# A change to a kernel

A Trainium2 kernel in Tile. Each change is traced through the code before it is run; then its result is given, and at the end why.

## The inputs

From the reference program:

~~~python
D_MODEL = 1024
BATCH = 1
SEQ = 256
DEPTH = 2
CHUNK = 64
Q_BLOCK = 128
ROPE_THETA = 10000.0
EPS = 1e-6
A_HEADS = 4
A_HEAD_DIM = 64
A_WIDTH = A_HEADS * 2 * A_HEAD_DIM
B_HEADS = 8
B_HEAD_DIM = 64
B_WIDTH = B_HEADS * B_HEAD_DIM
IDX_HEADS = 4
IDX_DIM = 64
TOPK_MAX = 256
C_HEADS = 8
C_HEAD_DIM = 64
C_WIDTH = C_HEADS * C_HEAD_DIM
C_LEFT_CHUNKS = 8
REL_CLIP = 256
N_EXPERTS = 16
N_GROUPS = 4
EXPERTS_PER_GROUP = N_EXPERTS // N_GROUPS
TOP_K = 2
D_FF_EXPERT = 512
N_BRANCHES = 3
IN_SIZES = (
    A_WIDTH, A_WIDTH, A_WIDTH,
    B_WIDTH, B_HEAD_DIM, B_HEAD_DIM,
    IDX_HEADS * IDX_DIM, IDX_DIM, IDX_HEADS,
    C_WIDTH, C_WIDTH, C_WIDTH,
    N_BRANCHES * D_MODEL,
)
IN_COLS = sum(IN_SIZES)
kernel_name = "hybrid_gated_diff_dsa_chunkband_grouped_moe"
~~~

The reference program's inputs, by name, type and shape:

~~~text
x: float32 [1, 256, 1024]
c: float32 [1, 1024]
positions: int32 [1, 256]
norm1_g: float32 [2, 1024]
norm2_g: float32 [2, 1024]
w_mod: float32 [2, 1024, 6144]
b_mod: float32 [2, 6144]
w_in: float32 [2, 1024, 7108]
lambda_q1: float32 [2, 64]
lambda_k1: float32 [2, 64]
lambda_q2: float32 [2, 64]
lambda_k2: float32 [2, 64]
a_norm_g: float32 [2, 128]
c_rel_bias: float32 [2, 8, 513]
w_branch_a: float32 [2, 512, 1024]
w_branch_b: float32 [2, 512, 1024]
w_branch_c: float32 [2, 512, 1024]
w_out: float32 [2, 1024, 1024]
router_w: float32 [1024, 16]
router_b: float32 [16]
exp_w1: float32 [2, 16, 1024, 512]
exp_w3: float32 [2, 16, 1024, 512]
exp_w2: float32 [2, 16, 512, 1024]
final_g: float32 [1024]
~~~

## The kernel

This version passes the check below. Parts that the changes do not touch are left out, as marked.

~~~python
import math
from contextlib import ExitStack
import numpy as np
import concourse.bass as bass
import concourse.tile as tile
from concourse import mybir
from concourse.masks import make_identity
F32 = mybir.dt.float32
F32R = mybir.dt.float32r
BF16 = mybir.dt.bfloat16
I32 = mybir.dt.int32
AF = mybir.ActivationFunctionType
ALU = mybir.AluOpType
AX = mybir.AxisListType
PSUM = bass.MemoryType.PSUM
SP = mybir.EngineType.SP
L = 2
D = 1024
T = 256
KT = D // 128
NE = 16
FF = 512
EPS = 1e-6
NEG = -1.0e30
PICKED = -3.0e30
TWO_PI = 2.0 * math.pi
PI_A, PI_B, PI_C = 6.28125, 1.9350051879882812e-3, 3.01991598195675e-7
ROUND = 12582912.0
PI_SAFE = 3.1415925
COLS = {
# ... lines 31 to 34 left out
}
def _pack(parts):
    at, o = {}, 0
    for n, w in parts:
        at[n] = (o, o + w)
        o += w
    return at, o
SM, SM_W = _pack((("bmod", 96), ("n1", 16), ("n2", 16), ("fg", 8), ("rb", 16), ("ag", 2), ("rw", 128)))
EARLY, EARLY_W = _pack((("c", 8), ("inv", 32), ("lq", 256), ("lk", 256)))
N_DENSE = 3
HEAVY = list(range(3, 8))
HEAVY_W = [-(-(2 * T // (i + 1)) // 8) * 8 for i in HEAVY]
HEAVY_OFF = [sum(HEAVY_W[:j]) for j in range(len(HEAVY))]
HEAVY_GROUPS = [[0, 1], [2, 3, 4]]
LIGHT_OFF = sum(HEAVY_W)
LIGHT0 = 8
SLOTS = LIGHT_OFF + 64 * (NE - LIGHT0)
SEQ = ["D0", "L0", "H0", "H1", "L1", "D1", "H2", "L2", "H3", "D2", "H4", "L3"]
ORDER = ["gB0", "bi", "bq", "aq", "ak", "av", "cq", "ck", "cv", "gB1", "gA0", "gA1"]
RAW_BUFS = 6
RAW_EXTRA = 1
HALF_BUFS = 4
NEAR = 6
MOD_PLAN = [{3: (0, 4), 5: (0, 5), 7: (0, 6), 9: (0, 7), 11: (0, 8), 13: (0, 9), 15: (1, 0), 17: (1, 1)},
            {3: (1, 6), 5: (1, 7), 7: (1, 8), 9: (1, 9)}]
ROUTE_MODS = [[(1, 2), (1, 3), (0, 10), (0, 11)], [(1, 10), (1, 11)]]
EDGE_MODS = [4, 5]
FILL_A = 2
def expert_steps():
    steps, prev, rest = [], None, []
    for name in SEQ:
        outs = rest
        if prev is not None:
            outs = outs + [("out", prev, x) for x in range(3 if prev[0] == "D" else 5)]
        for x in range(4):
            steps.append(("in", name, x))
            n = 2 if x == 0 and rest else 1
            steps += outs[:n]
            outs = outs[n:]
        prev, rest = name, outs
    return steps + rest + [("out", prev, x) for x in range(3 if prev[0] == "D" else 5)]
class Unit:
    __slots__ = ("src", "n", "key", "tile", "slot", "halves", "block")
    def __init__(self, key, src, n=512, block=None):
        self.key, self.src, self.n, self.block = key, src, n, block
        self.tile, self.slot, self.halves = None, None, None
class Kernel:
    def __init__(self, ctx, tc, a):
        self.ctx, self.tc, self.a = ctx, tc, a
        self.nc = tc.nc
        self.g = ctx.enter_context(tc.tile_pool(name="g", bufs=1))
        self.ring = ctx.enter_context(tc.tile_pool(name="ring", bufs=1))
        self.ps = ctx.enter_context(tc.tile_pool(name="ps", bufs=1, space=PSUM))
        self.stream, self.issued = [], 0
        self.slots = [f"raw{i}" for i in range(RAW_BUFS)]
        self.e = None
        self.preps = []
        self.prep_at = 0
        self.ready = set()
        self.n_names = 0
    def nm(self, s):
        self.n_names += 1
        return f"{s}{self.n_names}"
    def psum(self, tag):
        return self.ps.tile([128, 512], F32, tag=tag, name=self.nm(tag), bufs={"mm": 3, "t": 2, "y": 3}[tag])
    def t(self, pool, shape, dt, tag, bufs=1):
        return pool.tile(shape, dt, tag=tag, name=self.nm(tag), bufs=bufs)
    def add(self, key, src, n=512, block=None, split=True):
        u = Unit(key, src, n, block)
        self.stream.append(u)
        if split:
            self.preps.append(u)
    def pump(self):
        while self.issued < len(self.stream):
            u = self.stream[self.issued]
            if u.block is not None and u.block not in self.ready:
                return
            fits = [x for x in self.slots if x[0] == "r" or u.block is not None]
            if not fits:
                return
            u.slot = fits[0]
            self.slots.remove(u.slot)
            u.tile = self.t(self.ring if u.slot[0] == "r" else self.e, [128, 4, 512], F32, u.slot)
            self.nc.sync.dma_start(u.tile[:, :, :u.n], u.src())
            self.issued += 1
    def raw(self, key):
        for u in self.stream:
            if u.key == key:
                assert u.tile is not None, key
                return u
        raise KeyError(key)
    def release(self, u):
        if u.slot[0] == "r" or self.e is not None:
            self.slots.append(u.slot)
        self.pump()
    def prep_one(self):
# ... lines 131 to 140 left out
        hi = self.t(self.ring, [128, 2, 512], F32R, "hi", HALF_BUFS)
        lo = self.t(self.ring, [128, 2, 512], F32R, "lo", HALF_BUFS)
# ... lines 143 to 148 left out
        return True
    def split_to(self, u, h, ahead=2):
        want = 2 * self.preps.index(u) + h
        ahead = min(ahead, 2 * len(self.preps) - 1 - want)
        while self.prep_at <= want:
            assert self.prep_one(), u.key
        near = self.stream.index(u) + NEAR
        while self.prep_at <= want + ahead and self.stream.index(self.preps[self.prep_at // 2]) <= near:
            if not self.prep_one():
                break
        return u.halves[h]
    def prologue(self):
        nc, g, a = self.nc, self.g, self.a
        t = self.t
        tmp = self.tc.tile_pool(name="pro", bufs=1)
# ... lines 164 to 168 left out
        S = {k: self.sm[:, o:e] for k, (o, e) in SM.items()}
# ... lines 170 to 173 left out
        self.xT = t(g, [128, KT, T], F32, "xT")
# ... lines 175 to 178 left out
        self.ones = t(g, [128, 128], F32, "ones")
# ... lines 180 to 200 left out
        cs = t(pro, [128, 8], F32, "cs")
# ... lines 202 to 241 left out
        tmp.__exit__(None, None, None)
        self.mod = [t(g, [128, 6, 8], F32, f"mod{l}") for l in range(L)]
        self.scale = [[t(g, [128, 8], F32, f"sc{l}{j}") for j in range(2)] for l in range(L)]
    def mod_matmul(self, l, c):
        nc = self.nc
        acc = self.psum("mm")
        for h in range(2):
            u = self.raw(("mod", l, c, h))
            for q in range(4):
                nc.tensor.matmul(acc[32 * q:32 * q + 32], self.cact[:, 4 * h + q, :], u.tile[:, q, :],
                                 start=(h == 0), stop=(h == 1), tile_position=(0, 32 * q), skip_group_check=True)
            self.release(u)
        sb = self.t(self.g, [128, 512], F32, "modsb", 2)
        nc.scalar.copy(sb, acc)
        return sb
    def mod_finish(self, l, c, sb):
        nc = self.nc
        tp = self.psum("t")
        for b in range(4):
            nc.tensor.transpose(tp[:, 128 * b:128 * b + 128], sb[:, 128 * b:128 * b + 128], self.ident)
        j, k0 = divmod(4 * c, 8)
        out = self.mod[l][:, j, k0:k0 + 4]
        nc.vector.tensor_reduce(out, tp.rearrange("p (b q r) -> p b q r", b=4, q=4)[:, :, :, 0], axis=AX.X, op=ALU.add)
        o = SM["bmod"][0] + 48 * l + 4 * c
        nc.vector.tensor_add(out, out, self.sm[:, o:o + 4])
        if j in (1, 4):
            o = SM["n1" if j == 1 else "n2"][0] + 8 * l + k0
            nc.vector.scalar_tensor_tensor(self.scale[l][j // 4][:, k0:k0 + 4], out, 1.0, self.sm[:, o:o + 4],
                                           op0=ALU.add, op1=ALU.mult)
    def mod_chunk(self, l, c):
        self.mod_finish(l, c, self.mod_matmul(l, c))
    def table(self, func):
        self.nc.scalar.activation(self.junk, self.eps, func)
    def sum_squares(self, acc, k, router=False):
        nc = self.nc
        for tt in range(2 if router else 0):
            nc.tensor.matmul(acc[:, 17 * tt:17 * tt + 16], self.xT[:, k, 128 * tt:128 * tt + 128], self.srw[:, k],
                             start=(k == 0 and tt == 0), stop=(k == KT - 1), skip_group_check=True)
        sq = self.t(self.g, [128, T], F32, "uv", 2)
        nc.scalar.activation(sq, self.xT[:, k], AF.Square)
        for tt in range(2):
            nc.tensor.matmul(acc[:, 17 * tt + 16:17 * tt + 17], sq[:, 128 * tt:128 * tt + 128], self.ones[:, 0:1],
                             start=(k == 0 and tt == 0 and not router), stop=(k == KT - 1), skip_group_check=True)
    def rstd(self, acc):
        nc = self.nc
        r = self.t(self.g, [128, 2], F32, "rst")
        nc.scalar.activation(r, acc[:, :34].rearrange("p (a e) -> p a e", a=2)[:, :, 16], AF.Sqrt, bias=self.eps,
                             scale=1.0 / D)
        nc.vector.reciprocal(r, r)
        return r
    def spread(self, r):
        nc = self.nc
        std = self.t(self.g, [128, T], F32, "std")
        for tt in range(2):
            nc.vector.tensor_scalar(std[:, 128 * tt:128 * tt + 128], self.ident, r[:, tt:tt + 1], None, op0=ALU.mult)
        ps = self.psum("t")
        nc.tensor.matmul(ps[:, :T], self.ones, std, start=True, stop=True)
        return ps[:, :T]
    def router_terms(self, l):
        nc = self.nc
        rw = self.S["rw"].rearrange("p (k e) -> p k e", k=KT)
        self.srw = self.t(self.g, [128, KT, 16], F32, "srw")
        nc.vector.tensor_tensor(self.srw, rw, self.scale[l][1].unsqueeze(2).to_broadcast([128, KT, 16]), op=ALU.mult)
        srs = self.t(self.g, [128, T], F32, "uv", 2)[:, :128]
        nc.vector.tensor_tensor(srs.rearrange("p (k e) -> p k e", k=KT), rw, self.mod[l][:, 3].unsqueeze(2).to_broadcast([128, KT, 16]), op=ALU.mult)
        tp = self.psum("t")
        nc.tensor.matmul(tp[:, :128], self.ones, srs, start=True, stop=True)
        self.cst = self.t(self.g, [128, 16], F32, "cst")
        nc.vector.tensor_reduce(self.cst, tp[:, :128].rearrange("p (k e) -> p e k", k=KT), axis=AX.X, op=ALU.add)
    def modulate(self, rstd, scale, shift):
        nc = self.nc
        self.uh = self.t(self.g, [128, KT, T], F32R, "uh")
        self.ul = self.t(self.g, [128, KT, T], F32R, "ul")
        low = None
        for k in range(KT):
            v = self.t(self.g, [128, T], F32, "uv", 2)
            nc.vector.scalar_tensor_tensor(v, self.xT[:, k], scale[:, k:k + 1], rstd, op0=ALU.mult, op1=ALU.mult)
            sh = shift[:, k:k + 1]
            nc.scalar.activation(self.uh[:, k], v, AF.Identity, bias=sh)
            if low is not None:
                self.low_part(*low)
            low = (k, v, sh)
            if k == KT - 1:
                self.low_part(*low)
            if k % 2:
                yield
    def u_parts(self):
        return [[x[:, k] for k in range(KT)] for x in (self.uh, self.ul)]
    def low_part(self, k, v, sh):
        self.nc.vector.scalar_tensor_tensor(self.ul[:, k], v, sh, self.uh[:, k].bitcast(F32), op0=ALU.add,
                                            op1=ALU.subtract)
    def by_token(self, key, outs):
        nc = self.nc
        for h in range(2):
            u = self.raw((*key, h))
            for q in range(2):
                hi, lo = self.split_to(u, q)
                for tt in range(2):
                    o = outs[tt][:, :u.n]
                    for k in range(2):
                        kk = 4 * h + 2 * q + k
                        uh = self.uh[:, kk, 128 * tt:128 * tt + 128]
                        ul = self.ul[:, kk, 128 * tt:128 * tt + 128]
                        nc.tensor.matmul(o, uh, hi[:, k, :u.n], start=(kk == 0), stop=False)
                        nc.tensor.matmul(o, uh, lo[:, k, :u.n], start=False, stop=False)
                        nc.tensor.matmul(o, ul, hi[:, k, :u.n], start=False, stop=(kk == 7))
            yield
    def by_channel(self, key, outs, mh, ml):
        nc = self.nc
        for h in range(2):
            u = self.raw((*key, h))
            for q in range(2):
                hi, lo = self.split_to(u, q)
                for b in range(4):
                    o = outs[b // 2][:, T * (b % 2):T * (b % 2) + T]
                    cs = slice(128 * b, 128 * b + 128)
                    for k in range(2):
                        kk = 4 * h + 2 * q + k
                        nc.tensor.matmul(o, hi[:, k, cs], mh[kk], start=(kk == 0 and b % 2 == 0), stop=False,
                                         skip_group_check=True)
                        nc.tensor.matmul(o, hi[:, k, cs], ml[kk], start=False, stop=False, skip_group_check=True)
                        nc.tensor.matmul(o, lo[:, k, cs], mh[kk], start=False, stop=(kk == 7),
                                         skip_group_check=True)
            yield
    def rope(self, ps, tt, n):
        nc = self.nc
        nh = n // 64
        r = self.t(self.w, [128, 512], F32, "rope", 2)
        s = self.t(self.w, [128, 512], F32, "rope_s", 1)
        v = ps[:, :n].rearrange("p (h e) -> p h e", e=64)
        rv = r[:, :n].rearrange("p (h e) -> p h e", e=64)
        sv = s[:, :n].rearrange("p (h e) -> p h e", e=64)
        nc.vector.tensor_mul(rv, v, self.cos[:, tt].unsqueeze(1).to_broadcast([128, nh, 64]))
        nc.vector.tensor_mul(sv[:, :, 0:32], v[:, :, 32:64],
                             self.sin[:, tt, 0:32].unsqueeze(1).to_broadcast([128, nh, 32]))
        nc.vector.tensor_mul(sv[:, :, 32:64], v[:, :, 0:32],
                             self.sin[:, tt, 32:64].unsqueeze(1).to_broadcast([128, nh, 32]))
        return r, s
    def to_channels(self, r, dst, tt):
        nc = self.nc
        tp = self.psum("t")
        for b in range(4):
            nc.tensor.transpose(tp[:, 128 * b:128 * b + 128], r[:, 128 * b:128 * b + 128], self.ident)
        nc.scalar.copy(dst[:, :, 128 * tt:128 * tt + 128], tp.rearrange("p (b q) -> p b q", b=4))
    def post_rope(self, outs):
        rs = []
        for tt in range(2):
            r, s = self.rope(outs[tt], tt, 512)
            self.nc.vector.tensor_add(r, r, s)
            rs.append(r)
        return rs
    def post_bi(self, outs):
        nc = self.nc
        self.vB = self.t(self.w, [128, 2, 64], F32, "vB")
# ... lines 396 to 417 left out
    def hide(self, v, qt):
        nk = 256 if qt else 128
        self.nc.vector.memset(v[0:64, :, nk - 64:nk], NEG)
    def pick(self, qt):
        nc = self.nc
        nk = 256 if qt else 128
        s = self.scores(qt, self.qkB, (1, 2), self.qkB, lambda b: 3)
        rel = self.t(self.w, [128, 2, 512], F32, "p", 2)
        for r in range(2):
            nc.scalar.activation(rel[:, r, :2 * nk], s[r][:, :2 * nk], AF.Relu)
        sc = self.t(self.w, [128, T], F32, f"sc{qt}")
        for h in range(4):
            v = rel[:, h % 2, nk * (h // 2):nk * (h // 2) + nk]
            w = self.iw[:, qt, h:h + 1]
            if h == 0:
                nc.vector.tensor_scalar(sc[:, :nk], v, w, None, op0=ALU.mult)
            else:
                nc.vector.scalar_tensor_tensor(sc[:, :nk], v, w, sc[:, :nk], op0=ALU.mult, op1=ALU.add)
        self.hide(sc[:, :nk].unsqueeze(1), qt)
        self.sc[qt] = sc
    def top(self, qt, rounds):
        nc = self.nc
        nk = 256 if qt else 128
        sc = self.sc[qt][:, :nk]
        for _ in range(rounds):
            m8 = self.t(self.w, [128, 8], F32, "m8", 2)
            nc.vector.max(m8, sc)
            nc.vector.match_replace(sc, m8, sc, PICKED)
    def top_mask(self, qt):
        nk = 256 if qt else 128
        sc = self.sc[qt][:, :nk]
        self.nc.vector.tensor_scalar(sc, sc, 0.5 * (NEG + PICKED), NEG, op0=ALU.is_gt, op1=ALU.mult)
# ... lines 450 to 532 left out
        nc.scalar.activation(rs, self.ssA, AF.Sqrt, bias=self.eps, scale=1.0 / 128.0)
# ... lines 534 to 538 left out
    def turn_a(self):
# ... lines 540 to 542 left out
        for qt in range(2):
# ... lines 544 to 549 left out
            nc.vector.scalar_tensor_tensor(yl[:, :, qs], tv, g, yh[:, :, qs].bitcast(F32), op0=ALU.mult,
                                           op1=ALU.subtract)
    def branch(self, br, c, first, last):
        nc = self.nc
        u = self.raw(("br", self.l, br, c))
        yh, yl = self.y[br]
        halves = [self.split_to(u, 0, 3), self.split_to(u, 1)]
        for d in range(2):
            o = self.psum("mm")
            for e in range(2):
                oo = o[:, T * e:T * e + T]
                cs = slice(128 * (2 * d + e), 128 * (2 * d + e) + 128)
                for b in range(4):
                    hi, lo = halves[b // 2]
                    nc.tensor.matmul(oo, hi[:, b % 2, cs], yh[:, b], start=(b == 0), stop=False)
                    nc.tensor.matmul(oo, hi[:, b % 2, cs], yl[:, b], start=False, stop=False)
                    nc.tensor.matmul(oo, lo[:, b % 2, cs], yh[:, b], start=False, stop=(b == 3))
            ks = slice(4 * c + 2 * d, 4 * c + 2 * d + 2)
            gate = self.sg[br][:, ks]
            nc.vector.tensor_mul(gate, gate, o.rearrange("p (e t) -> p e t", e=2))
            if not first:
                m = self.sg[self.acc][:, ks]
                nc.vector.tensor_add(m, m, gate)
                if last:
                    nc.scalar.copy(self.mh[c][:, 2 * d:2 * d + 2], m)
                    nc.vector.tensor_sub(self.ml[c][:, 2 * d:2 * d + 2], m, self.mh[c][:, 2 * d:2 * d + 2].bitcast(F32))
    def mixers(self, l):
        nc, a = self.nc, self.a
        self.l = l
        w = self.w
        self.sc, self.y, self.sg = {}, {}, {}
        t = self.t
        after = {}
        def at(step, fn):
            after.setdefault(step, []).append(fn)
        order = ORDER
        step_of = {c: 2 * i for i, c in enumerate(order)}
        held = {}
        self.ssA = t(w, [128, 2, 4], F32, "ssA")
        def post(c):
            outs = held[c]
            if c == "bi":
                held["r_bi"] = self.post_bi(outs)
            elif c in ("bq", "aq", "ak"):
                held["r_" + c] = self.post_rope(outs)
            elif c in ("av", "cv"):
                v = t(w, [128, 2, 512], F32, "v")
                setattr(self, "v" + c[0].upper(), v)
                for tt in range(2):
                    nc.scalar.copy(v[:, tt], outs[tt])
            elif c in ("cq", "ck"):
                v = t(w, [128, 4, T], F32, c[1], 2 if c[1] == "q" else 1)
                setattr(self, c[1] + "C", v)
                for d in range(2):
                    nc.scalar.copy(v[:, 2 * d:2 * d + 2], outs[d].rearrange("p (e t) -> p e t", e=2))
            else:
                br, i = c[1], int(c[2])
                if i == 0:
                    self.sg[br] = t(w, [128, KT, T], F32, "sg", 2)
                for d in range(2):
                    k = 4 * i + 2 * d
                    nc.scalar.copy(self.sg[br][:, k:k + 2], outs[d].rearrange("p (e t) -> p e t", e=2))
        def flip(c):
            if c == "bi":
                dst = self.qkB = t(w, [128, 4, T], F32, "qkB")
            else:
                dst = t(w, [128, 4, T], F32, c[1], 2 if c[1] == "q" else 1)
                setattr(self, c[1] + c[0].upper(), dst)
            for tt in range(2):
                self.to_channels(held["r_" + c][tt], dst, tt)
        def new_y(br):
            self.y[br] = (t(w, [128, 4, T], F32R, "yh", 3), t(w, [128, 4, T], F32R, "yl", 3))
        for c in ("bi", "bq", "aq", "ak"):
            at(step_of[c] + 2, lambda c=c: flip(c))
        at(5, lambda: self.pick(1))
        at(5, lambda: self.pick(0))
        at(6, lambda: self.top(1, 4))
        at(7, lambda: self.top(1, 4))
        at(7, lambda: self.top(0, 4))
        at(8, lambda: self.top(0, 4))
        at(8, lambda: (self.top_mask(0), self.top_mask(1)))
        state = {}
        def job(name, br, qt, blocks, s0):
            def first():
                q = {"A": lambda: self.qA, "B": lambda: self.qB, "C": lambda: self.qC}[br]()
                k = {"A": lambda: self.kA, "B": lambda: self.qkB, "C": lambda: self.kC}[br]()
                s = self.scores(qt, q, blocks, k, (lambda b: 0) if br == "B" else (lambda b: b))
                state[name] = self.softmax(br, qt, blocks, s)
            at(s0 + 2, lambda: state.__setitem__(name, self.turn(br, state[name])))
            at(s0 + 3, lambda: self.values(br, qt, blocks, state.pop(name)))
            at(s0, first)
        def load_bias():
            self.bias = t(w, [128, 8, T], F32, "bias")
            nc.sync.dma_start(self.bias, a["bias"][l])
# ... lines 644 to 658 left out
        job("C2", "C", 1, (2, 3), 19)
        job("C0", "C", 0, (0, 1, 2, 3), 20)
        mods = MOD_PLAN[l]
        step = 0
        for i, c in enumerate(order):
            held[c] = [self.psum("mm") for _ in range(2)]
            gen = (self.by_token if c in ("bi", "bq", "aq", "ak", "av", "cv") else
                   lambda key, outs: self.by_channel(key, outs, *self.u_parts()))(("in", l, c), held[c])
            for _ in gen:
                last = step == step_of[c] + 1
                if last:
                    post(c)
                for fn in after.get(step, ()):
                    fn()
                if step - 1 in mods:
                    self.mod_finish(*mods[step - 1], held.pop("mod"))
                if step in mods:
                    held["mod"] = self.mod_matmul(*mods[step])
                step += 1
        n = step
        done = [s for s in after if s >= n]
        def drain():
            for s in sorted(done):
                for fn in after[s]:
                    fn()
        if done:
            drain()
        for br in ("B", "A"):
            nc.scalar.activation(self.sg[br], self.sg[br], AF.Sigmoid)
        self.acc = "B"
        self.branch("B", 0, True, False)
        self.branch("B", 1, True, False)
        self.branch("A", 0, False, False)
        self.branch("A", 1, False, False)
        self.router_terms(l)
        for c in ("gC0", "gC1"):
            outs = [self.psum("mm") for _ in range(2)]
            for _ in self.by_channel(("in", l, c), outs, *self.u_parts()):
                pass
            if c == "gC0":
                self.sg["C"] = t(w, [128, KT, T], F32, "sg", 2)
# ... lines 700 to 705 left out
            else:
                self.table(AF.Sqrt)
            self.branch("C", int(c[2]), False, True)
        rt = self.psum("y")
        for oc in range(2):
            outs = [self.psum("mm") for _ in range(2)]
            for _ in self.by_channel(("out", l, oc), outs, *[[x[k // 4][:, k % 4] for k in range(KT)]
                                                             for x in (self.mh, self.ml)]):
                pass
            for b in range(4):
                k = 4 * oc + b
                nc.vector.scalar_tensor_tensor(self.xT[:, k], outs[b // 2][:, T * (b % 2):T * (b % 2) + T],
                                               self.mod[l][:, 2, k:k + 1], self.xT[:, k], op0=ALU.mult, op1=ALU.add)
                self.sum_squares(rt, k, True)
        return rt
    def route(self, l, rt, fill):
        nc, e = self.nc, self.e
        t = self.t
        S = self.S
        late = []
        def more(n=1):
            for _ in range(n):
                if fill:
                    if len(late) == 2:
                        lc, sb = late.pop(0)
                        self.mod_finish(*lc, sb)
                    lc = fill.pop(0)
                    late.append((lc, self.mod_matmul(*lc)))
        rv = rt[:, :34].rearrange("p (a e) -> p a e", a=2)
        rst = self.rstd(rt)
        lg = t(e, [128, 2, 16], F32, "lg")
        for tt in range(2):
            nc.vector.scalar_tensor_tensor(lg[:, tt], rv[:, tt, 0:16], rst[:, tt:tt + 1], self.cst, op0=ALU.mult,
                                           op1=ALU.add)
        self.aff = aff = t(e, [128, 2, 16], F32, "aff")
        nc.scalar.activation(aff, lg, AF.Sigmoid)
        self.table(AF.Silu)
        std = self.spread(rst)
        more(FILL_A)
        sel = t(e, [128, 2, 16], F32, "rsel")
        nc.vector.tensor_add(sel, aff, S["rb"].unsqueeze(1).to_broadcast([128, 2, 16]))
        s4 = sel.rearrange("p a (g i) -> p (a g) i", i=4)
# ... lines 748 to 770 left out
        nc.vector.tensor_scalar(maskb, sel, 0.5 * (NEG + PICKED), None, op0=ALU.is_lt)
        cnt = self.psum("mm")
        for tt in range(2):
            nc.tensor.matmul(cnt[:, :16], self.ones_bf, maskb[:, tt], start=(tt == 0), stop=(tt == 1))
        key = t(e, [128, 16], F32, "key")
        nc.vector.scalar_tensor_tensor(key, cnt[:, :16], 32.0, self.down16, op0=ALU.mult, op1=ALU.add)
        order = t(e, [128, 16], F32, "order")
        nc.vector.max(order[:, 0:8], key)
        nc.vector.match_replace(key, order[:, 0:8], key, NEG)
        nc.vector.max(order[:, 8:16], key)
        self.who = t(e, [128, 16], I32, "whoi")
        nc.vector.tensor_copy(self.who, order)
        nc.vector.tensor_scalar(self.who, self.who, 15, 15, op0=ALU.bitwise_and, op1=ALU.bitwise_xor)
        self.regs = {}
        self.ready.add(l)
        self.pump()
        for _ in self.modulate(std, self.scale[l][1], self.mod[l][:, 3]):
            if fill:
                more()
        for lc, sb in late:
            self.mod_finish(*lc, sb)
        assert not fill
    def places(self):
        nc, e = self.nc, self.e
        t = self.t
        aff, maskb = self.aff, self.maskb
        mask = t(e, [128, 2, 16], F32, "mask")
        nc.vector.tensor_copy(mask, maskb)
        who = t(e, [128, 16], F32, "who")
        nc.vector.tensor_copy(who, self.who)
        big = t(e, [128, 16, 16], F32, "big")
        at = t(e, [128, 16, 16], F32, "at")
        nc.vector.tensor_tensor(at, who.unsqueeze(2).to_broadcast([128, 16, 16]),
                                self.up16.unsqueeze(1).to_broadcast([128, 16, 16]), op=ALU.is_equal)
        comb = t(e, [128, 2, 16], F32, "comb")
        wsum = t(e, [128, 2], F32, "wsum")
        nc.vector.tensor_mul(comb, aff, mask)
        nc.vector.tensor_reduce(wsum, comb, axis=AX.X, op=ALU.add)
        nc.vector.reciprocal(wsum, wsum)
        nc.vector.tensor_tensor(comb, comb, wsum.unsqueeze(2).to_broadcast([128, 2, 16]), op=ALU.mult)
        self.combp = t(e, [128, 2, 16], F32, "combp")
        maskp = t(e, [128, 2, 16], F32, "maskp")
        for src, dst in ((mask, maskp), (comb, self.combp)):
            for tt in range(2):
                nc.vector.tensor_tensor(big, at, src[:, tt].unsqueeze(1).to_broadcast([128, 16, 16]), op=ALU.mult)
                nc.vector.tensor_reduce(dst[:, tt], big, axis=AX.X, op=ALU.add)
        nc.vector.tensor_copy(maskb, maskp)
        yield
        rk = self.psum("t")
        nc.tensor.matmul(rk[:, 0:16], self.tri, maskb[:, 0], start=True, stop=True)
        nc.tensor.matmul(rk[:, 16:32], self.ones_bf, maskb[:, 0], start=True, stop=False)
        nc.tensor.matmul(rk[:, 16:32], self.tri, maskb[:, 1], start=False, stop=True)
        rank2 = t(e, [128, 2, 16], F32, "rank2")
        nc.vector.scalar_tensor_tensor(rank2, maskp, -1024.0, rk[:, :32].rearrange("p (a e) -> p a e", a=2),
                                       op0=ALU.mult, op1=ALU.add)
        self.comb2 = t(e, [128, 2, 32], F32R, "comb2")
        nc.scalar.copy(self.comb2[:, :, 0:16], self.combp)
        nc.vector.tensor_sub(self.comb2[:, :, 16:32], self.combp, self.comb2[:, :, 0:16].bitcast(F32))
        self.oh = t(e, [128, 2, SLOTS], F32R, "oh")
        for tt in range(2):
            nc.vector.tensor_tensor(self.oh[:, tt, LIGHT_OFF:].rearrange("p (i s) -> p i s", s=64),
                                    self.slot[:, 0:64].unsqueeze(1).to_broadcast([128, NE - LIGHT0, 64]),
                                    rank2[:, tt, LIGHT0:].unsqueeze(2).to_broadcast([128, NE - LIGHT0, 64]),
                                    op=ALU.is_equal)
        yield
        for tt in range(2):
            for j, i in enumerate(HEAVY):
                o, wd = HEAVY_OFF[j], HEAVY_W[j]
                nc.vector.tensor_scalar(self.oh[:, tt, o:o + wd], self.slot[:, :wd], rank2[:, tt, i:i + 1], None,
                                        op0=ALU.is_equal)
        yield
    def reg(self, i):
        if i not in self.regs:
            self.regs[i] = self.nc.values_load(self.who[0:1, i:i + 1], engines=(SP,), min_val=0, max_val=NE - 1)
        return self.regs[i]
# ... lines 846 to 891 left out
        tp = self.psum("t")
# ... lines 893 to 904 left out
    def silu(self, p1, w):
        sil = self.t(self.e, [128, FF], F32, "sil", 2)
        self.nc.scalar.activation(sil[0:w], p1[0:w], AF.Silu)
        return sil
    def gated(self, sil, p3, weights):
        g = self.t(self.e, [128, FF], F32, "gg", 2)
        for r, col in weights:
            self.nc.vector.scalar_tensor_tensor(g[r], sil[r], col, p3[r], op0=ALU.mult, op1=ALU.mult)
        return g
    def residual(self, l, k, ps):
        nc = self.nc
        for b in range(2):
            nc.vector.scalar_tensor_tensor(self.xT[:, k + b], ps[:, T * b:T * b + T], self.mod[l][:, 5, k + b:k + b + 1],
                                           self.xT[:, k + b], op0=ALU.mult, op1=ALU.add)
    def turn_g(self, g, w, dst_h, dst_l, off):
        nc = self.nc
        tp = self.psum("t")
# ... lines 922 to 1007 left out
    def keep_y(self, o, c, w, yh, yl):
        cs = slice(512 * c, 512 * c + 512)
        self.nc.scalar.copy(yh[0:w, cs], o[0:w])
        self.nc.vector.tensor_sub(yl[0:w, cs], o[0:w], yh[0:w, cs].bitcast(F32))
# ... lines 1012 to 1085 left out
        gens = {}
# ... lines 1087 to 1090 left out
        outs = {"D": self.dense_out, "H": self.heavy_out, "L": self.light_out}
        for at, (what, name, x) in enumerate(expert_steps()):
# ... lines 1093 to 1109 left out
    def plan(self):
        a = self.a
        def block(w, r0, c0, n=512):
            return lambda: w[r0:r0 + 512, c0:c0 + n].rearrange("(k p) n -> p k n", p=128)
        def mod(l, c):
            for h in range(2):
                self.add(("mod", l, c, h), block(a["w_mod"][l], 512 * h, 512 * c), split=False)
        def proj(l, c):
            c0, n = COLS[c]
            for h in range(2):
                self.add(("in", l, c, h), block(a["w_in"][l], 512 * h, c0, n), n)
        order = ORDER
        for l in range(L):
            if l == 0:
                for c in range(4):
                    mod(0, c)
            for i, c in enumerate(order):
                c0, n = COLS[c]
                for h in range(2):
                    self.add(("in", l, c, h), block(a["w_in"][l], 512 * h, c0, n), n)
                    s = 2 * i + h
                    if s in MOD_PLAN[l]:
                        mod(*MOD_PLAN[l][s])
            for br in ("b", "a"):
                for c in range(2):
                    self.add(("br", l, br.upper(), c), block(a["w_branch_" + br][l], 0, 512 * c))
            for c in range(2):
                proj(l, f"gC{c}")
# ... lines 1138 to 1143 left out
            def expert(i, wn, h, split, l=l):
                def src():
                    r = self.reg(i)
                    if wn == "w2":
                        v = a["exp_w2"][l][bass.ds(r, 1), :, 512 * h:512 * h + 512]
                    else:
                        v = a["exp_" + wn][l][bass.ds(r, 1), 512 * h:512 * h + 512, :]
                    return v.rearrange("o (k p) n -> p (o k) n", p=128)
                self.add(("ex", l, i, wn, h), src, block=l, split=split)
# ... lines 1153 to 1160 left out
            if l == 0:
                for c in EDGE_MODS:
                    mod(1, c)
    def warm(self, n):
        for _ in range(n):
            self.prep_one()
    def build(self):
        nc, tc = self.nc, self.tc
        self.plan()
        self.prologue()
        acc = self.psum("y")
        for k in range(KT):
            self.sum_squares(acc, k)
        rstd = self.spread(self.rstd(acc))
        for c in range(4):
            self.mod_chunk(0, c)
        for l in range(L):
            m = self.mod[l]
            for _ in self.modulate(rstd, self.scale[l][0], m[:, 0]):
                self.warm(1)
            with tc.tile_pool(name=f"w{l}", bufs=1) as self.w:
                rt = self.mixers(l)
            with tc.tile_pool(name=f"e{l}", bufs=1) as self.e:
                self.slots += [f"x{i}" for i in range(RAW_EXTRA)]
                self.route(l, rt, list(ROUTE_MODS[l]))
                self.experts(l)
                self.slots = [x for x in self.slots if x[0] == "r"]
            self.e = None
            acc = self.psum("y")
            late = [(c, self.mod_matmul(1, c)) for c in (EDGE_MODS if l == 0 else ())]
            for k in range(KT):
                self.sum_squares(acc, k)
            rstd = self.spread(self.rstd(acc))
            for c, sb in late:
                self.mod_finish(1, c, sb)
        fg = self.S["fg"]
# ... lines 1197 to 1201 left out
def kernel(**inputs):
# ... lines 1203 to 1205 left out
    def cols(v):
        return v.reshape(-1, 128).T
    inv = (10000.0 ** (-np.arange(32) / 32)).astype(np.float32)
    rw = f["router_w"].reshape(KT, 128, NE).transpose(1, 0, 2)
    parts = {
        "c": cols(f["c"][0]), "bmod": cols(f["b_mod"].reshape(-1)), "n1": cols(f["norm1_g"].reshape(-1)),
        "n2": cols(f["norm2_g"].reshape(-1)), "fg": cols(f["final_g"]),
        "rb": np.broadcast_to(f["router_b"], (128, NE)), "ag": f["a_norm_g"].T,
        "inv": np.broadcast_to(inv, (128, 32)), "rw": rw.reshape(128, -1),
        "lq": np.broadcast_to(np.stack([f["lambda_q1"], f["lambda_q2"]], 1).reshape(-1), (128, 256)),
# ... lines 1216 to 1229 left out
    aps = {k[3:-5]: nc.dram_tensor(k, v.shape, mybir.dt.from_np(v.dtype), kind="ExternalInput").ap()
           for k, v in arrays.items()}
    aps["out"] = nc.dram_tensor("out_0_dram", (D, T), F32, kind="ExternalOutput").ap()
# ... lines 1233 to 1239 left out
~~~

## The check

Each version is built for the chip and then run in the instruction-level simulator with its race detector on. The run must end, and the outputs must be finite and agree with the reference within bounds. A version can fail by a data race, a semaphore race, a deadlock, NaN or inf, wrong values, a read of memory that it has not written, or a refusal by the build. The simulator fills memory that was never written with NaN and refuses most reads of bytes that still belong to an earlier tile. Tile gives a tile its slot at its first write; tiles of one tag take their slots in the order in which the code first writes them, while other ready work may be reordered; a deadlock over slots is found when the kernel is built. The race detector takes semaphore waits and drains, with what follows from them, as order. Queue order serves between TensorE's matmuls and transposes, except in the row-tile case below; on another engine it does not order a compute instruction's write after an earlier compute instruction's read, whatever the distance. It also counts as data races, when nothing orders them, two engines on one PSUM bank and 32-partition quadrant, reads included; two matmuls from different row tiles of one tiling mode into one bank and quadrant; and two Pool instructions in which different Q7 cores both read or both write the same 16 partitions, the cores being counted from each operand's start partition. A wait on an engine's compute instruction covers its earlier compute instructions. Most reads of SBUF or PSUM bytes last written under another tensor's name are refused, padding included.

## Change 1, to the kernel above

~~~diff
--- before.py
+++ after.py
@@ -59,7 +59,7 @@
             {3: (1, 6), 5: (1, 7), 7: (1, 8), 9: (1, 9)}]
 ROUTE_MODS = [[(1, 2), (1, 3), (0, 10), (0, 11)], [(1, 10), (1, 11)]]
 EDGE_MODS = [4, 5]
-FILL_A = 2
+START_MODS, SPLIT_MODS, N_SPLIT = [0, 2], [1, 3], 3
 def expert_steps():
     steps, prev, rest = [], None, []
     for name in SEQ:
@@ -73,6 +73,9 @@
             outs = outs[n:]
         prev, rest = name, outs
     return steps + rest + [("out", prev, x) for x in range(3 if prev[0] == "D" else 5)]
+def half_order(l):
+    n = N_SPLIT if l == 0 else 0
+    return ([(c, 0) for c in ORDER[:n]] + [(c, 1) for c in ORDER[:n]] + [(c, h) for c in ORDER[n:] for h in range(2)])
 class Unit:
     __slots__ = ("src", "n", "key", "tile", "slot", "halves", "block")
     def __init__(self, key, src, n=512, block=None):
@@ -242,17 +245,19 @@
         tmp.__exit__(None, None, None)
         self.mod = [t(g, [128, 6, 8], F32, f"mod{l}") for l in range(L)]
         self.scale = [[t(g, [128, 8], F32, f"sc{l}{j}") for j in range(2)] for l in range(L)]
-    def mod_matmul(self, l, c):
-        nc = self.nc
-        acc = self.psum("mm")
+    def mod_matmul(self, l, c, tag="mm"):
+        nc = self.nc
+        acc = self.psum(tag)
         for h in range(2):
             u = self.raw(("mod", l, c, h))
             for q in range(4):
                 nc.tensor.matmul(acc[32 * q:32 * q + 32], self.cact[:, 4 * h + q, :], u.tile[:, q, :],
                                  start=(h == 0), stop=(h == 1), tile_position=(0, 32 * q), skip_group_check=True)
             self.release(u)
+        return acc
+    def mod_copy(self, acc):
         sb = self.t(self.g, [128, 512], F32, "modsb", 2)
-        nc.scalar.copy(sb, acc)
+        self.nc.scalar.copy(sb, acc)
         return sb
     def mod_finish(self, l, c, sb):
         nc = self.nc
@@ -268,8 +273,8 @@
             o = SM["n1" if j == 1 else "n2"][0] + 8 * l + k0
             nc.vector.scalar_tensor_tensor(self.scale[l][j // 4][:, k0:k0 + 4], out, 1.0, self.sm[:, o:o + 4],
                                            op0=ALU.add, op1=ALU.mult)
-    def mod_chunk(self, l, c):
-        self.mod_finish(l, c, self.mod_matmul(l, c))
+    def mod_chunk(self, l, c, tag="mm"):
+        self.mod_finish(l, c, self.mod_copy(self.mod_matmul(l, c, tag)))
     def table(self, func):
         self.nc.scalar.activation(self.junk, self.eps, func)
     def sum_squares(self, acc, k, router=False):
@@ -302,34 +307,31 @@
         rw = self.S["rw"].rearrange("p (k e) -> p k e", k=KT)
         self.srw = self.t(self.g, [128, KT, 16], F32, "srw")
         nc.vector.tensor_tensor(self.srw, rw, self.scale[l][1].unsqueeze(2).to_broadcast([128, KT, 16]), op=ALU.mult)
-        srs = self.t(self.g, [128, T], F32, "uv", 2)[:, :128]
+        self.srs = srs = self.t(self.g, [128, T], F32, "uv", 2)[:, :128]
         nc.vector.tensor_tensor(srs.rearrange("p (k e) -> p k e", k=KT), rw, self.mod[l][:, 3].unsqueeze(2).to_broadcast([128, KT, 16]), op=ALU.mult)
+    def router_shift(self):
+        nc = self.nc
         tp = self.psum("t")
-        nc.tensor.matmul(tp[:, :128], self.ones, srs, start=True, stop=True)
+        nc.tensor.matmul(tp[:, :128], self.ones, self.srs, start=True, stop=True)
         self.cst = self.t(self.g, [128, 16], F32, "cst")
         nc.vector.tensor_reduce(self.cst, tp[:, :128].rearrange("p (k e) -> p e k", k=KT), axis=AX.X, op=ALU.add)
     def modulate(self, rstd, scale, shift):
         nc = self.nc
         self.uh = self.t(self.g, [128, KT, T], F32R, "uh")
         self.ul = self.t(self.g, [128, KT, T], F32R, "ul")
-        low = None
-        for k in range(KT):
-            v = self.t(self.g, [128, T], F32, "uv", 2)
-            nc.vector.scalar_tensor_tensor(v, self.xT[:, k], scale[:, k:k + 1], rstd, op0=ALU.mult, op1=ALU.mult)
-            sh = shift[:, k:k + 1]
-            nc.scalar.activation(self.uh[:, k], v, AF.Identity, bias=sh)
-            if low is not None:
-                self.low_part(*low)
-            low = (k, v, sh)
-            if k == KT - 1:
-                self.low_part(*low)
-            if k % 2:
-                yield
+        for k0 in range(0, KT, 2):
+            vs = []
+            for k in (k0, k0 + 1):
+                v = self.t(self.g, [128, T], F32, "uv", 2)
+                nc.vector.scalar_tensor_tensor(v, self.xT[:, k], scale[:, k:k + 1], rstd, op0=ALU.mult, op1=ALU.mult)
+                nc.scalar.activation(self.uh[:, k], v, AF.Identity, bias=shift[:, k:k + 1])
+                vs.append(v)
+            for k in (k0, k0 + 1):
+                nc.vector.scalar_tensor_tensor(self.ul[:, k], vs[k - k0], shift[:, k:k + 1],
+                                               self.uh[:, k].bitcast(F32), op0=ALU.add, op1=ALU.subtract)
+            yield
     def u_parts(self):
         return [[x[:, k] for k in range(KT)] for x in (self.uh, self.ul)]
-    def low_part(self, k, v, sh):
-        self.nc.vector.scalar_tensor_tensor(self.ul[:, k], v, sh, self.uh[:, k].bitcast(F32), op0=ALU.add,
-                                            op1=ALU.subtract)
     def by_token(self, key, outs):
         nc = self.nc
         for h in range(2):
@@ -346,22 +348,30 @@
                         nc.tensor.matmul(o, uh, lo[:, k, :u.n], start=False, stop=False)
                         nc.tensor.matmul(o, ul, hi[:, k, :u.n], start=False, stop=(kk == 7))
             yield
-    def by_channel(self, key, outs, mh, ml):
-        nc = self.nc
+    def by_channel(self, key, outs, mh, ml, done=None):
+        nc = self.nc
+        def part(b, q, h, hi, lo):
+            o = outs[b // 2][:, T * (b % 2):T * (b % 2) + T]
+            cs = slice(128 * b, 128 * b + 128)
+            for k in range(2):
+                kk = 4 * h + 2 * q + k
+                nc.tensor.matmul(o, hi[:, k, cs], mh[kk], start=(kk == 0 and b % 2 == 0), stop=False,
+                                 skip_group_check=True)
+                nc.tensor.matmul(o, hi[:, k, cs], ml[kk], start=False, stop=False, skip_group_check=True)
+                nc.tensor.matmul(o, lo[:, k, cs], mh[kk], start=False, stop=(kk == 7), skip_group_check=True)
         for h in range(2):
             u = self.raw((*key, h))
-            for q in range(2):
-                hi, lo = self.split_to(u, q)
+            if h == 1 and done is not None:
+                halves = [self.split_to(u, 0, 1), self.split_to(u, 1)]
                 for b in range(4):
-                    o = outs[b // 2][:, T * (b % 2):T * (b % 2) + T]
-                    cs = slice(128 * b, 128 * b + 128)
-                    for k in range(2):
-                        kk = 4 * h + 2 * q + k
-                        nc.tensor.matmul(o, hi[:, k, cs], mh[kk], start=(kk == 0 and b % 2 == 0), stop=False,
-                                         skip_group_check=True)
-                        nc.tensor.matmul(o, hi[:, k, cs], ml[kk], start=False, stop=False, skip_group_check=True)
-                        nc.tensor.matmul(o, lo[:, k, cs], mh[kk], start=False, stop=(kk == 7),
-                                         skip_group_check=True)
+                    for q in range(2):
+                        part(b, q, h, *halves[q])
+                    done(b)
+            else:
+                for q in range(2):
+                    hi, lo = self.split_to(u, q)
+                    for b in range(4):
+                        part(b, q, h, hi, lo)
             yield
     def rope(self, ps, tt, n):
         nc = self.nc
@@ -573,7 +583,7 @@
                 if last:
                     nc.scalar.copy(self.mh[c][:, 2 * d:2 * d + 2], m)
                     nc.vector.tensor_sub(self.ml[c][:, 2 * d:2 * d + 2], m, self.mh[c][:, 2 * d:2 * d + 2].bitcast(F32))
-    def mixers(self, l):
+    def mixers(self, l, parts):
         nc, a = self.nc, self.a
         self.l = l
         w = self.w
@@ -582,8 +592,7 @@
         after = {}
         def at(step, fn):
             after.setdefault(step, []).append(fn)
-        order = ORDER
-        step_of = {c: 2 * i for i, c in enumerate(order)}
+        last = {c: i for i, (c, h) in enumerate(half_order(l)) if h == 1}
         held = {}
         self.ssA = t(w, [128, 2, 4], F32, "ssA")
         def post(c):
@@ -620,7 +629,7 @@
         def new_y(br):
             self.y[br] = (t(w, [128, 4, T], F32R, "yh", 3), t(w, [128, 4, T], F32R, "yl", 3))
         for c in ("bi", "bq", "aq", "ak"):
-            at(step_of[c] + 2, lambda c=c: flip(c))
+            at(last[c] + 1, lambda c=c: flip(c))
         at(5, lambda: self.pick(1))
         at(5, lambda: self.pick(0))
         at(6, lambda: self.top(1, 4))
@@ -659,22 +668,32 @@
         job("C2", "C", 1, (2, 3), 19)
         job("C0", "C", 0, (0, 1, 2, 3), 20)
         mods = MOD_PLAN[l]
-        step = 0
-        for i, c in enumerate(order):
-            held[c] = [self.psum("mm") for _ in range(2)]
-            gen = (self.by_token if c in ("bi", "bq", "aq", "ak", "av", "cv") else
-                   lambda key, outs: self.by_channel(key, outs, *self.u_parts()))(("in", l, c), held[c])
-            for _ in gen:
-                last = step == step_of[c] + 1
-                if last:
-                    post(c)
-                for fn in after.get(step, ()):
-                    fn()
-                if step - 1 in mods:
-                    self.mod_finish(*mods[step - 1], held.pop("mod"))
-                if step in mods:
-                    held["mod"] = self.mod_matmul(*mods[step])
-                step += 1
+        for _ in range(2 if l == 0 else 4):
+            next(parts)
+            self.warm(1)
+        gens = {}
+        tags = iter(("mm", "mm", "mm", "y", "y", "y") if l == 0 else ())
+        for step, (c, h) in enumerate(half_order(l)):
+            if h == 0:
+                held[c] = [self.psum(next(tags, "mm")) for _ in range(2)]
+                key = ("in", l, c)
+                gens[c] = (self.by_token(key, held[c]) if c in ("bi", "bq", "aq", "ak", "av", "cv") else
+                           self.by_channel(key, held[c], *self.u_parts()))
+            next(gens[c])
+            if h == 1:
+                post(c)
+            for fn in after.get(step, ()):
+                fn()
+            if step - 1 in mods:
+                self.mod_finish(*mods[step - 1], held.pop("mod"))
+            if step in mods:
+                held["mod"] = self.mod_copy(self.mod_matmul(*mods[step]))
+            if l == 0 and step == N_SPLIT - 1:
+                for m in SPLIT_MODS:
+                    self.mod_chunk(0, m, "t")
+                for _ in parts:
+                    self.warm(1)
+        step += 1
         n = step
         done = [s for s in after if s >= n]
         def drain():
@@ -685,12 +704,13 @@
             drain()
         for br in ("B", "A"):
             nc.scalar.activation(self.sg[br], self.sg[br], AF.Sigmoid)
+        self.router_terms(l)
         self.acc = "B"
         self.branch("B", 0, True, False)
         self.branch("B", 1, True, False)
         self.branch("A", 0, False, False)
         self.branch("A", 1, False, False)
-        self.router_terms(l)
+        self.router_shift()
         for c in ("gC0", "gC1"):
             outs = [self.psum("mm") for _ in range(2)]
             for _ in self.by_channel(("in", l, c), outs, *self.u_parts()):
@@ -709,30 +729,37 @@
         rt = self.psum("y")
         for oc in range(2):
             outs = [self.psum("mm") for _ in range(2)]
-            for _ in self.by_channel(("out", l, oc), outs, *[[x[k // 4][:, k % 4] for k in range(KT)]
-                                                             for x in (self.mh, self.ml)]):
-                pass
-            for b in range(4):
+            def done(b):
                 k = 4 * oc + b
                 nc.vector.scalar_tensor_tensor(self.xT[:, k], outs[b // 2][:, T * (b % 2):T * (b % 2) + T],
                                                self.mod[l][:, 2, k:k + 1], self.xT[:, k], op0=ALU.mult, op1=ALU.add)
-                self.sum_squares(rt, k, True)
+                if k:
+                    self.sum_squares(rt, k - 1, True)
+            for _ in self.by_channel(("out", l, oc), outs, *[[x[k // 4][:, k % 4] for k in range(KT)]
+                                                             for x in (self.mh, self.ml)], done):
+                pass
+        self.sum_squares(rt, KT - 1, True)
         return rt
     def route(self, l, rt, fill):
         nc, e = self.nc, self.e
         t = self.t
         S = self.S
-        late = []
-        def more(n=1):
-            for _ in range(n):
-                if fill:
-                    if len(late) == 2:
-                        lc, sb = late.pop(0)
-                        self.mod_finish(*lc, sb)
-                    lc = fill.pop(0)
-                    late.append((lc, self.mod_matmul(*lc)))
+        held, late = [], []
+        def more():
+            if fill:
+                lc = fill.pop(0)
+                held.append((lc, self.mod_matmul(*lc)))
+        def settle():
+            while held:
+                lc, acc = held.pop(0)
+                late.append((lc, self.mod_copy(acc)))
+        def finish():
+            while late:
+                lc, sb = late.pop(0)
+                self.mod_finish(*lc, sb)
         rv = rt[:, :34].rearrange("p (a e) -> p a e", a=2)
         rst = self.rstd(rt)
+        more()
         lg = t(e, [128, 2, 16], F32, "lg")
         for tt in range(2):
             nc.vector.scalar_tensor_tensor(lg[:, tt], rv[:, tt, 0:16], rst[:, tt:tt + 1], self.cst, op0=ALU.mult,
@@ -741,7 +768,7 @@
         nc.scalar.activation(aff, lg, AF.Sigmoid)
         self.table(AF.Silu)
         std = self.spread(rst)
-        more(FILL_A)
+        more()
         sel = t(e, [128, 2, 16], F32, "rsel")
         nc.vector.tensor_add(sel, aff, S["rb"].unsqueeze(1).to_broadcast([128, 2, 16]))
         s4 = sel.rearrange("p a (g i) -> p (a g) i", i=4)
@@ -772,6 +799,7 @@
         cnt = self.psum("mm")
         for tt in range(2):
             nc.tensor.matmul(cnt[:, :16], self.ones_bf, maskb[:, tt], start=(tt == 0), stop=(tt == 1))
+        settle()
         key = t(e, [128, 16], F32, "key")
         nc.vector.scalar_tensor_tensor(key, cnt[:, :16], 32.0, self.down16, op0=ALU.mult, op1=ALU.add)
         order = t(e, [128, 16], F32, "order")
@@ -784,11 +812,18 @@
         self.regs = {}
         self.ready.add(l)
         self.pump()
-        for _ in self.modulate(std, self.scale[l][1], self.mod[l][:, 3]):
-            if fill:
-                more()
-        for lc, sb in late:
-            self.mod_finish(*lc, sb)
+        parts = self.modulate(std, self.scale[l][1], self.mod[l][:, 3])
+        next(parts)
+        finish()
+        more()
+        more()
+        next(parts)
+        settle()
+        next(parts)
+        finish()
+        self.warm(2)
+        for _ in parts:
+            self.warm(1)
         assert not fill
     def places(self):
         nc, e = self.nc, self.e
@@ -1118,18 +1153,18 @@
             c0, n = COLS[c]
             for h in range(2):
                 self.add(("in", l, c, h), block(a["w_in"][l], 512 * h, c0, n), n)
-        order = ORDER
         for l in range(L):
             if l == 0:
-                for c in range(4):
+                for c in START_MODS:
                     mod(0, c)
-            for i, c in enumerate(order):
+            for s, (c, h) in enumerate(half_order(l)):
                 c0, n = COLS[c]
-                for h in range(2):
-                    self.add(("in", l, c, h), block(a["w_in"][l], 512 * h, c0, n), n)
-                    s = 2 * i + h
-                    if s in MOD_PLAN[l]:
-                        mod(*MOD_PLAN[l][s])
+                self.add(("in", l, c, h), block(a["w_in"][l], 512 * h, c0, n), n)
+                if s in MOD_PLAN[l]:
+                    mod(*MOD_PLAN[l][s])
+                if l == 0 and s == N_SPLIT - 1:
+                    for m in SPLIT_MODS:
+                        mod(0, m)
             for br in ("b", "a"):
                 for c in range(2):
                     self.add(("br", l, br.upper(), c), block(a["w_branch_" + br][l], 0, 512 * c))
@@ -1172,14 +1207,12 @@
         for k in range(KT):
             self.sum_squares(acc, k)
         rstd = self.spread(self.rstd(acc))
-        for c in range(4):
+        for c in START_MODS:
             self.mod_chunk(0, c)
         for l in range(L):
-            m = self.mod[l]
-            for _ in self.modulate(rstd, self.scale[l][0], m[:, 0]):
-                self.warm(1)
+            self.warm(2)
             with tc.tile_pool(name=f"w{l}", bufs=1) as self.w:
-                rt = self.mixers(l)
+                rt = self.mixers(l, self.modulate(rstd, self.scale[l][0], self.mod[l][:, 0]))
             with tc.tile_pool(name=f"e{l}", bufs=1) as self.e:
                 self.slots += [f"x{i}" for i in range(RAW_EXTRA)]
                 self.route(l, rt, list(ROUTE_MODS[l]))
@@ -1187,7 +1220,7 @@
                 self.slots = [x for x in self.slots if x[0] == "r"]
             self.e = None
             acc = self.psum("y")
-            late = [(c, self.mod_matmul(1, c)) for c in (EDGE_MODS if l == 0 else ())]
+            late = [(c, self.mod_copy(self.mod_matmul(1, c))) for c in (EDGE_MODS if l == 0 else ())]
             for k in range(KT):
                 self.sum_squares(acc, k)
             rstd = self.spread(self.rstd(acc))
~~~

### Trace

1. Diff in order.
- Constants: `FILL_A` goes; `START_MODS`, `SPLIT_MODS`, `N_SPLIT` and `half_order` arrive.
- `mod_matmul` gets a tag and returns the PSUM tile; `mod_copy` fills `modsb`.
- `router_terms` splits; `srs` (tag `uv`) is read in `router_shift`.
- `modulate` works in pairs of `uv` tiles.
- `by_channel` gains `done`, with b outermost in the second half.
- `mixers` takes the generator `parts`; layer 0 runs three projections by halves, with tags `mm` and `y`.
- The out projection calls `sum_squares(rt, k - 1)` one block late.
- `route` delays its mod copies and warms three preps.
- `plan` follows `half_order`; `build` warms two preps before the mixers.

2. Order of halves. `half_order(0)` gives gB0/0, bi/0, bq/0, gB0/1, bi/1, bq/1, then aq/0, aq/1 and so on, 24 entries. `last` gives gB0 3, bi 4, bq 5, aq 7, ak 9. Flips land at 5, 6, 8, 10. At step 5 flip(bi) is registered before both `pick` calls, so `qkB` is written before `scores` takes it. In layer 1 flip(bi) is at 4. After the loop `step += 1` gives 24, as before.

3. Does any half read `uh` before it is written? Two `next(parts)` in layer 0 write k=0..3. Half 0 uses kk=0..3. Modulating k=0..3 needs shift from chunk 0 and scale from chunk 2 (divmod(8,8)=(1,0)), which are `START_MODS`. After step 2, chunks 1 and 3 give shift and scale k=4..7, and the rest of `parts` follows, before gB0/1 reads kk=4. `u_parts()` is evaluated after the first `next(parts)`, so it has the new tile. Every read has its earlier writer.

4. Raw stream, six ring slots. Units 0-3 are the start mods, 4 gB0/0, 5 bi/0, 6 bq/0, 7-10 mods 1 and 3, 11 gB0/1, 12-13 mod(0,4), 14 bi/1. Four mod releases issue 6..9. The release inside `prep_one` is among left-out lines; taking it after the second half of a unit, `warm(2)` and two `warm(1)` issue 10 and 11. So `raw` finds units 7-10 at step 2. Their releases issue 14 onward. Stream order and consumption order agree, so the assertion holds.

5. PSUM tags in layer 0. `mm` holds gB0 twice and bi[0]; `y` holds bi[1], bq[0], bq[1], after the build's `acc` was read by `rstd`. `t` holds the spread rstd until the last part. `mod_chunk(0, 1, "t")` needs a `t` slot for acc, then another for `tp`. Could `tp` need the slot of rstd, whose last read depends on this chunk? Slots come from a free pool: acc's slot is free once `mod_copy` has read it, and nothing in that copy waits for `tp`. The slot of rstd is not required. At step 3 the mod's `mm` comes after `post("gB0")` has read both of its tiles. No cycle forms.

6. Rope tiles, two slots. At step 5 `post("bq")` comes in the code before flip(bi), while r_bi may hold both `rope` slots (`post_bi` is partly left out). The third rope write waits for the transposes of r_bi. Do these wait on that write? They need r_bi, `ident` and a `t` slot, then `nc.scalar.copy` into `qkB`. The vector write at the head of its queue blocks neither TensorE nor ScalarE, and the earlier `t` user, mod_finish(0,4), has its vector reads before it. The wait resolves; it costs time only.

7. hi/lo, four slots each. Layer 0: four preps before step 0. At step 2 preps 6 and 7 are made, then two warms make 8 and 9: exactly four outstanding. Layer 1: `warm(2)` plus four makes up to six with no matmul between in code order. Prep #5 needs the slot of #1, read by gB0/0 kk=0,1, which need part 0 of `modulate`; #6 needs #2, kk=2,3, part 1. Prep #5 is written after part 2 and #6 after part 3. Even with each engine in code order the needed parts precede the blocked preps, and the `mm` banks of gB0 depend on neither. This closes too, as far as the printed lines reach; whether experts leave extra preps outstanding is left out.

8. `uv`, two slots. v0 and v1 are both held until their low parts, then v2 takes one. `srs` keeps one slot across the branches, which take no `uv` tile, and `router_shift` reads it under `self.srs`. The move needs mod chunks 6-9, finished by step 14 in layer 0 and 10 in layer 1.

9. `done` in the out projection. After part(b=0), VectorE reads the first T columns of `outs[0]` while TensorE next writes columns T..2T of the same bank. The Trainium skill's PSUM page makes two engines on one bank and quadrant an error. Tile tracks dependencies by bank, so the b=1 matmul waits for the read and the read waits for the matmuls. Half 1 has `start` False everywhere, so no written bits are cleared and b=1 goes on accumulating. Halves: `split_to(u, 0, 1)` and `split_to(u, 1)` leave at most four tiles outstanding, the last reusing the slot consumed by the h=0, q=1 matmuls.

10. Sums of squares. done(1) calls k=0, ..., done(3) of oc=1 calls k=6, then k=7 closes. `start` occurs once, at k=0, tt=0, on the first matmul into `rt`. xT k-1 was updated in the previous `done`. `stop` comes at k=7, before `rstd`.

11. `route`. Two accs plus `cnt` fill three `mm` slots; `settle` copies both into two `modsb` slots, and `finish` frees them before the next two. Whether lines 748-770 take `mm` is not shown; such a tile would be released by its own readers. Layer 0 uses four fills, layer 1 two, so `assert not fill` holds. The first two mods are still taken before `ready.add`, the others after. Chunks (1,2) and (1,3) finish before layer 1. Three warms fit four half slots.

12. Operands. `mod_matmul` into tag `t` keeps its four column tiles and 512 fp32 columns, one bank. Interleaved by_token groups lie in distinct banks, so a `start` clears none of another's bits. No tile grew.

13. Weighing. No fault was found in printed lines. The riskiest access is the VectorE read of `outs[b // 2]` between matmuls of one bank, closed by Tile's bank-level order and `start` False in half 1; next come the rope and hi waits, closed by steps 6 and 7. The forecast is a pass, with doubt left for hidden uses in `prep_one`, `experts` and `post_bi`.

Verdict before the run: it passes the check (chance of passing: 82 in 100).

### Result

The version passed the check.

## Why change 1 passed

A near version read memory that it had not written, or went out of bounds:

~~~text
RuntimeError: Attempt to read data for sbuf tensor ul70_259 (id: 69) accessed memory that's uninitialized
~~~

From that version to this one:

~~~diff
--- before.py
+++ after.py
@@ -320,22 +320,17 @@
         self.uh = self.t(self.g, [128, KT, T], F32R, "uh")
         self.ul = self.t(self.g, [128, KT, T], F32R, "ul")
-        low = None
-        for k in range(KT):
-            v = self.t(self.g, [128, T], F32, "uv", 2)
-            nc.vector.scalar_tensor_tensor(v, self.xT[:, k], scale[:, k:k + 1], rstd, op0=ALU.mult, op1=ALU.mult)
-            sh = shift[:, k:k + 1]
-            nc.scalar.activation(self.uh[:, k], v, AF.Identity, bias=sh)
-            if low is not None:
-                self.low_part(*low)
-            low = (k, v, sh)
-            if k == KT - 1:
-                self.low_part(*low)
-            if k % 2:
-                yield
+        for k0 in range(0, KT, 2):
+            vs = []
+            for k in (k0, k0 + 1):
+                v = self.t(self.g, [128, T], F32, "uv", 2)
+                nc.vector.scalar_tensor_tensor(v, self.xT[:, k], scale[:, k:k + 1], rstd, op0=ALU.mult, op1=ALU.mult)
+                nc.scalar.activation(self.uh[:, k], v, AF.Identity, bias=shift[:, k:k + 1])
+                vs.append(v)
+            for k in (k0, k0 + 1):
+                nc.vector.scalar_tensor_tensor(self.ul[:, k], vs[k - k0], shift[:, k:k + 1],
+                                               self.uh[:, k].bitcast(F32), op0=ALU.add, op1=ALU.subtract)
+            yield
     def u_parts(self):
         return [[x[:, k] for k in range(KT)] for x in (self.uh, self.ul)]
-    def low_part(self, k, v, sh):
-        self.nc.vector.scalar_tensor_tensor(self.ul[:, k], v, sh, self.uh[:, k].bitcast(F32), op0=ALU.add,
-                                            op1=ALU.subtract)
     def by_token(self, key, outs):
         nc = self.nc
~~~

The change starts the projections while `modulate` is only part run. In layer 0 `mixers` calls `next(parts)` twice and then issues the first halves of gB0, bi and bq. These read kk = 0 to 3 of both `uh` and `ul`.

The near version yielded `if k % 2`, but its `low_part` ran one k late. At the yield after k = 3 it had written `uh` 0 to 3 and `ul` only 0 to 2. Only k = 7 flushed its own low part. The first halves' matmuls with kk = 3 therefore came in the code before the write of `ul[:, 3]`, and nothing could make them wait for it. The message names a tensor `ul70_259` as uninitialized. It does not name the reading instruction; likely it is the first such matmul, in gB0.

Here each pass over `(k0, k0 + 1)` writes both `self.ul[:, k]` slices before its `yield`, so two calls cover `ul` 0 to 3. The rest of `parts` runs at `N_SPLIT - 1`, before gB0's second half reads kk = 4.

The kernel before the change used the lagging form safely, because `build` and `route` exhausted the generator before any projection. The deciding rule comes from the code's order of write and read, and the message confirms it.

The trace in hindsight. The forecast was right. Step 3 decided it: it asks about `uh` only, yet "Two `next(parts)` in layer 0 write k=0..3" also holds for `ul` in this code. It never names the low parts' place before the yield, and step 13 ranks the bank read in `done` and the rope and hi waits above it.

Steps 4, 6, 7 and 11 leaned on left-out lines (`prep_one`, `post_bi`, `experts`, `route`). The pass settles that no slot deadlock, refused read or detected race arises there. It does not settle anything about the chip.

To carry over. When a generator that used to be exhausted is consumed in part, list at each `yield` which slices of every output tile are written, lagging ones such as `ul` included, and compare them with what the code reads before the next call.
